# Start-up loads split over two DMA queues, start-up conversions reordered, and more weight-residual work moved from the vector engine to GpSimd

A Trainium2 kernel in raw Bass, reviewed for correctness before it was run.

## The reference

~~~python
import jax, jax.numpy as jnp
from jax import lax
import numpy as np
D_MODEL = 1024
BATCH = 1
SEQ = 256
DEPTH = 2
ATTN_GROUPS = ((128, 1), (512, 4), (2048, 16))
N_GROUPS = 3
ATTN_HEADS = 8
ATTN_HEAD_DIM = 128
ATTN_WIDTH = ATTN_HEADS * ATTN_HEAD_DIM
RET_HEADS = 4
RET_KEY_DIM = 256
RET_VAL_DIM = 512
RET_QK_WIDTH = RET_HEADS * RET_KEY_DIM
RET_V_WIDTH = RET_HEADS * RET_VAL_DIM
RET_CHUNK = 128
ROPE_BASE = 10000.0
D_FF = 2816
CONV_WIDTH = 3
PLE_DIM = 256
MAX_POS_OFFSET = 4096
IN_SIZES = (N_GROUPS * 3 * ATTN_WIDTH, RET_QK_WIDTH, RET_QK_WIDTH, RET_V_WIDTH, RET_V_WIDTH, D_MODEL, D_MODEL)
N_IN = sum(IN_SIZES)
DN_ALPHA = (2 * DEPTH) ** 0.25
DN_BETA = (8 * DEPTH) ** -0.25
LN_EPS = 1e-5
GN_EPS = 1e-6
kernel_name = 'hybrid_dilated_attn_retention_convffn_deepnorm'
def layer_norm(x, g, b):
    xf = x.astype(jnp.float32)
    mu = xf.mean(-1, keepdims=True)
    var = jnp.square(xf - mu).mean(-1, keepdims=True)
    return ((xf - mu) * lax.rsqrt(var + LN_EPS) * g + b).astype(x.dtype)
def dilated_window_attention(q, k, v, window, dilation):
    b, s, h, dh = q.shape
    span = window // dilation
    blk = span
    sub_len = -(-s // dilation)
    sub_len = -(-sub_len // blk) * blk
    s_pad = sub_len * dilation
    nb = sub_len // blk
    def to_blocks(t):
        t = jnp.pad(t.astype(jnp.float32), ((0, 0), (0, s_pad - s), (0, 0), (0, 0)))
        t = t.reshape(b, sub_len, dilation, h, dh).transpose(0, 2, 3, 1, 4)
        return t.reshape(b, dilation, h, nb, blk, dh)
    def with_prev(t):
        prev = jnp.pad(t, ((0, 0), (0, 0), (0, 0), (1, 0), (0, 0), (0, 0)))[:, :, :, :-1]
        return jnp.concatenate([prev, t], axis=4)
    qb = to_blocks(q)
    kc = with_prev(to_blocks(k))
    vc = with_prev(to_blocks(v))
    scores = jnp.einsum('brhnqd,brhnkd->brhnqk', qb, kc) * (dh ** -0.5)
    q_idx = jnp.arange(blk)[:, None] + blk
    k_idx = jnp.arange(2 * blk)[None, :]
    dist = q_idx - k_idx
    band = (dist >= 0) & (dist <= span)
    valid = (jnp.arange(nb)[:, None, None] * blk + k_idx[None] - blk) >= 0
    mask = band[None] & valid
    scores = jnp.where(mask, scores, -jnp.inf)
    m = scores.max(-1, keepdims=True)
    pr = jnp.exp(scores - m)
    denom = pr.sum(-1, keepdims=True)
    out = jnp.einsum('brhnqk,brhnkd->brhnqd', pr, vc) / denom
    lse = (m + jnp.log(denom))[..., 0]
    out = out.reshape(b, dilation, h, sub_len, dh).transpose(0, 3, 1, 2, 4).reshape(b, s_pad, h, dh)[:, :s]
    lse = lse.reshape(b, dilation, h, sub_len).transpose(0, 3, 1, 2).reshape(b, s_pad, h)[:, :s]
    return out, lse
def rotary(t, positions):
    half = t.shape[-1] // 2
    freq = jnp.power(ROPE_BASE, -jnp.arange(half, dtype=jnp.float32) / half)
    ang = positions.astype(jnp.float32)[:, :, None, None] * freq
    cos, sin = jnp.cos(ang), jnp.sin(ang)
    t1, t2 = t[..., :half], t[..., half:]
    return jnp.concatenate([t1 * cos - t2 * sin, t1 * sin + t2 * cos], axis=-1)
def chunkwise_retention(q, k, v, positions):
    b, s, h, dk = q.shape
    dv = v.shape[-1]
    c = RET_CHUNK
    nc = s // c
    q = rotary(q.astype(jnp.float32), positions)
    k = rotary(k.astype(jnp.float32), positions) * (dk ** -0.5)
    v = v.astype(jnp.float32)
    log_gamma = jnp.log1p(-jnp.exp2(-5.0 - jnp.arange(h, dtype=jnp.float32)))
    idx = jnp.arange(c, dtype=jnp.float32)
    rel = idx[:, None] - idx[None, :]
    intra_decay = jnp.where(rel >= 0, jnp.exp(log_gamma[:, None, None] * jnp.maximum(rel, 0.0)), 0.0)
    query_decay = jnp.exp(log_gamma[:, None] * (idx + 1.0))[:, :, None]
    key_decay = jnp.exp(log_gamma[:, None] * (c - 1.0 - idx))[:, :, None]
    chunk_decay = jnp.exp(log_gamma * c)[:, None, None]
    def chunks(t):
        return t.reshape(b, nc, c, h, t.shape[-1]).transpose(1, 0, 3, 2, 4)
    def step(state, qkv):
        qc, kc, vc = qkv
        inner = jnp.einsum('bhqk,bhkv->bhqv', jnp.einsum('bhqd,bhkd->bhqk', qc, kc) * intra_decay, vc)
        cross = jnp.einsum('bhqd,bhdv->bhqv', qc, state) * query_decay
        state = chunk_decay * state + jnp.einsum('bhkd,bhkv->bhdv', kc, vc * key_decay)
        return state, inner + cross
    state0 = jnp.zeros((b, h, dk, dv), jnp.float32)
    _, out = lax.scan(step, state0, (chunks(q), chunks(k), chunks(v)))
    return out.transpose(1, 0, 3, 2, 4).reshape(b, s, h, dv)
def head_group_norm(y, g, bias):
    b, s, h, dv = y.shape
    mu = y.mean(-1, keepdims=True)
    var = jnp.square(y - mu).mean(-1, keepdims=True)
    y = (y - mu) * lax.rsqrt(var + GN_EPS)
    return y.reshape(b, s, h * dv) * g + bias
def token_mixer(x, positions, w_in, w_attn_proj, w_ret_proj, ret_gn_g, ret_gn_b, w_out):
    b, s, _ = x.shape
    proj = x @ w_in
    offsets = [int(o) for o in np.cumsum(IN_SIZES)[:-1]]
    attn_qkv, ret_q, ret_k, ret_v, ret_g, gate_a, gate_r = jnp.split(proj, offsets, axis=-1)
    attn_qkv = attn_qkv.reshape(b, s, N_GROUPS, 3, ATTN_HEADS, ATTN_HEAD_DIM)
    outs, lses = [], []
    for gi, (window, dilation) in enumerate(ATTN_GROUPS):
        o, l = dilated_window_attention(attn_qkv[:, :, gi, 0], attn_qkv[:, :, gi, 1], attn_qkv[:, :, gi, 2], window, dilation)
        outs.append(o)
        lses.append(l)
    weights = jax.nn.softmax(jnp.stack(lses, 0), axis=0)[..., None]
    attn = (weights * jnp.stack(outs, 0)).sum(0).reshape(b, s, ATTN_WIDTH).astype(x.dtype)
    ret = chunkwise_retention(ret_q.reshape(b, s, RET_HEADS, RET_KEY_DIM), ret_k.reshape(b, s, RET_HEADS, RET_KEY_DIM), ret_v.reshape(b, s, RET_HEADS, RET_VAL_DIM), positions)
    ret = head_group_norm(ret, ret_gn_g, ret_gn_b)
    ret = (jax.nn.silu(ret_g.astype(jnp.float32)) * ret).astype(x.dtype)
    merged = jax.nn.sigmoid(gate_a) * (attn @ w_attn_proj) + jax.nn.sigmoid(gate_r) * (ret @ w_ret_proj)
    return merged @ w_out
def conv_ffn(x, w_up, conv_w, conv_b, w_down):
    h = x @ w_up
    h = lax.conv_general_dilated(h, conv_w[:, None, :].astype(h.dtype), window_strides=(1,), padding=((CONV_WIDTH - 1, 0),), dimension_numbers=('NWC', 'WIO', 'NWC'), feature_group_count=h.shape[-1]) + conv_b
    gate, up = jnp.split(h, 2, axis=-1)
    return (jax.nn.gelu(gate) * up) @ w_down
def setup_inputs(seed: int = 0) -> dict:
    key = jax.random.key(seed)
    ks = jax.random.split(key, 20)
    f32 = jnp.float32
    def nrm(k, shape, scale):
        return jax.random.normal(k, shape, f32) * scale
    x = nrm(ks[0], (BATCH, SEQ, D_MODEL), 1.0)
    p = nrm(ks[1], (DEPTH, BATCH, SEQ, PLE_DIM), 1.0)
    offset = jax.random.randint(ks[2], (BATCH, 1), 0, MAX_POS_OFFSET, dtype=jnp.int32)
    positions = offset + jnp.arange(SEQ, dtype=jnp.int32)[None, :]
    w_in = nrm(ks[3], (DEPTH, D_MODEL, N_IN), D_MODEL ** -0.5)
    w_attn_proj = nrm(ks[4], (DEPTH, ATTN_WIDTH, D_MODEL), ATTN_WIDTH ** -0.5)
    w_ret_proj = nrm(ks[5], (DEPTH, RET_V_WIDTH, D_MODEL), RET_V_WIDTH ** -0.5)
    ret_gn_g = 1.0 + nrm(ks[6], (DEPTH, RET_V_WIDTH), 0.02)
    ret_gn_b = nrm(ks[7], (DEPTH, RET_V_WIDTH), 0.02)
    w_out = nrm(ks[8], (DEPTH, D_MODEL, D_MODEL), D_MODEL ** -0.5 * DN_BETA)
    ln1_g = 1.0 + nrm(ks[9], (DEPTH, D_MODEL), 0.02)
    ln1_b = nrm(ks[10], (DEPTH, D_MODEL), 0.02)
    w_up = nrm(ks[11], (DEPTH, D_MODEL, 2 * D_FF), D_MODEL ** -0.5)
    conv_w = nrm(ks[12], (DEPTH, CONV_WIDTH, 2 * D_FF), CONV_WIDTH ** -0.5)
    conv_b = nrm(ks[13], (DEPTH, 2 * D_FF), 0.02)
    w_down = nrm(ks[14], (DEPTH, D_FF, D_MODEL), D_FF ** -0.5 * DN_BETA)
    w_ple_gate = nrm(ks[15], (DEPTH, D_MODEL, D_MODEL), D_MODEL ** -0.5)
    w_ple_proj = nrm(ks[16], (DEPTH, PLE_DIM, D_MODEL), PLE_DIM ** -0.5 * DN_BETA)
    ln2_g = 1.0 + nrm(ks[17], (DEPTH, D_MODEL), 0.02)
    ln2_b = nrm(ks[18], (DEPTH, D_MODEL), 0.02)
    return {'x': x, 'p': p, 'positions': positions, 'w_in': w_in, 'w_attn_proj': w_attn_proj, 'w_ret_proj': w_ret_proj, 'ret_gn_g': ret_gn_g, 'ret_gn_b': ret_gn_b, 'w_out': w_out, 'ln1_g': ln1_g, 'ln1_b': ln1_b, 'w_up': w_up, 'conv_w': conv_w, 'conv_b': conv_b, 'w_down': w_down, 'w_ple_gate': w_ple_gate, 'w_ple_proj': w_ple_proj, 'ln2_g': ln2_g, 'ln2_b': ln2_b}
def reference(x, p, positions, w_in, w_attn_proj, w_ret_proj, ret_gn_g, ret_gn_b, w_out, ln1_g, ln1_b, w_up, conv_w, conv_b, w_down, w_ple_gate, w_ple_proj, ln2_g, ln2_b):
    for i in range(DEPTH):
        mix = token_mixer(x, positions, w_in[i], w_attn_proj[i], w_ret_proj[i], ret_gn_g[i], ret_gn_b[i], w_out[i])
        x = layer_norm(DN_ALPHA * x + mix, ln1_g[i], ln1_b[i])
        ple = jax.nn.sigmoid(x @ w_ple_gate[i]) * (p[i] @ w_ple_proj[i])
        x = layer_norm(DN_ALPHA * x + conv_ffn(x, w_up[i], conv_w[i], conv_b[i], w_down[i]) + ple, ln2_g[i], ln2_b[i])
    return x
_drawn_inputs = setup_inputs
def setup_inputs(seed=0):
    import zlib
    import numpy as np
    out = dict(_drawn_inputs(seed))
    spreads = {}
    factors = {'ret_gn_g': 8.0, 'ret_gn_b': 8.0, 'conv_b': 6.12}
    for name, (base, spread) in spreads.items():
        noise = np.random.default_rng([zlib.crc32(name.encode()), seed]).standard_normal(out[name].shape)
        drawn = base * np.exp(spread * noise) if base else spread * noise
        out[name] = __import__('jax').numpy.asarray(drawn.astype(out[name].dtype))
    for name, factor in factors.items():
        out[name] = (out[name] * factor).astype(out[name].dtype)
    return out
~~~

## The kernel before

This version passed the check below.

Parts that the change does not touch are left out, as marked.

~~~python
from contextlib import ExitStack
import concourse.bass as bass
import numpy as np
from concourse import mybir
F32 = mybir.dt.float32
F32R = mybir.dt.float32r
I32 = mybir.dt.int32
ACT = mybir.ActivationFunctionType
ALU = mybir.AluOpType
AX = mybir.AxisListType
P = 128
D = 1024
SEQ = 256
DEPTH = 2
TT = SEQ // P
KT = D // P
HEADS = 8
GROUPS = ((128, 1), (512, 4), (2048, 16))
NG = len(GROUPS)
RH = 4
RV = 512
D_FF = 2816
PLE = 256
ALPHA = (2 * DEPTH) ** 0.25
LN_EPS = 1e-5
GN_EPS = 1e-6
ATT_SCALE = float(P) ** -0.5
RET_SCALE = 256.0 ** -0.5
MASKED = -1e30
CH = 256
CE = KT * CH
RING = 3
# ... lines 33 to 35 left out
NJ = 4
C_MIX = 15
C_MERGE = NJ * C_MIX
C_PLE = C_MERGE + 6 * NJ
NF = D_FF // CH
C_MLP = C_PLE + 6
C_LAYER = C_MLP + 3 * NF
assert C_LAYER % RING == 0 and C_MERGE % RING == 0 and C_PLE % RING == 0 and C_MLP % RING == 0
CE_PLE = 2 * 512 + 2 * SEQ
USES = (20 + 4 + 2 + NF, 20 + 4 + 2 + NF, 20 + 4 + 2, 4 + 4 + 2)
U_MERGE = (20, 20, 20, 4)
U_PLE = (24, 24, 24, 8)
U_MLP = (26, 26, 26, 10)
NB = 2 * D_FF // P
PC_CW, PC_CB = 0, 3 * NB
PC_GG = PC_CB + NB
PC_GB = PC_GG + 16
PC_LN = PC_GB + 16
NPC = PC_LN + 4 * KT
CC_MASK = 0
CC_DEC = CC_MASK + NG * 256
CC_ID = CC_DEC + RH * 256
CC_FREQ = CC_ID + P
NCC = CC_FREQ + 1
TWO_PI = 2.0 * np.pi
# ... lines 61 to 63 left out
ROUND = 12582912.0
PI_IN = 3.1415925
def program(nc, x, xT, positions, w_in, w_attn_proj, w_ret_proj, w_out, w_up, w_down,
            w_ple_gate, ple_operands, ln_rows, feature_params, constants, out):
    ctx = ExitStack()
    with ctx:
        def sb(name, shape, dt=F32):
            return ctx.enter_context(nc.sbuf_tensor(name, shape, dt))
        def sem(name):
            return ctx.enter_context(nc.semaphore(name))
# ... lines 74 to 76 left out
        X = sb("X", [P, TT, D])
# ... lines 78 to 84 left out
        mid_lo = sb("mid_lo", [P, 2, 2, SEQ], F32R)
        const = sb("const", [P, NCC])
        feat = sb("feat", [P, NPC])
        cosT = sb("cosT", [P, SEQ])
# ... lines 89 to 113 left out
        Y = view(2048, (TT, D))
        xT_f = view(4096, (KT, SEQ))
        ple = view(6144, (TT, D))
        sig = view(8192, (2, 512))
# ... lines 118 to 122 left out
        ple_sig = view(12808, (512,))
        mask = const[:, CC_MASK:CC_DEC].rearrange("p (g k) -> p g k", g=NG)
        decay = const[:, CC_DEC:CC_ID].rearrange("p (h k) -> p h k", h=RH)
        ident = const[:, CC_ID:CC_ID + P]
        st_gn = stat[:, 0:12]
        mv_gn = stat[:, 12:16].rearrange("p (t s) -> p t s", t=TT)
# ... lines 129 to 131 left out
        mv_ln = stat[:, 44:48].rearrange("p (t s) -> p t s", t=TT)
        ve_ln = stat[:, 48:50]
        rs_ln = stat[:, 50:52]
        neg_max = stat[:, 52:54]
        row_sum = stat[:, 54:56]
        row_inv = stat[:, 56:58]
        row_max = stat[:, 58:60]
        half_neg = stat[:, 60:62]
        bank = [ctx.enter_context(nc.psum_tensor(f"bank{i}", [P, 512], F32)) for i in range(4)]
        acc = [ctx.enter_context(nc.psum_tensor(f"acc{i}", [P, 512], F32)) for i in range(4)]
        raw_loaded = [sem(f"raw_loaded{s}") for s in range(RING)]
        hi_ready = sem("hi_ready")
        lo_ready = sem("lo_ready")
        chunk_done = sem("chunk_done")
        bank_read = [sem(f"bank_read{i}") for i in range(4)]
        const_in, angle_in, x_in, feat_in, rows_in, stored = (sem(n) for n in (
            "const_in", "angle_in", "x_in", "feat_in", "rows_in", "stored"))
        xT_in = [sem(f"xT_in{t}") for t in range(TT)]
        angle_step, rotary_ready = sem("angle_step"), sem("rotary_ready")
        exponent_set, zeros_set, hpad_zeroed = sem("exponent_set"), sem("zeros_set"), sem("hpad_zeroed")
# ... lines 152 to 164 left out
        acc_part_done = sem("acc_part_done")
        ln_sum, ln_stats, ln_mean_var, ln_var_eps, ln_rstd, ln_y = (sem(n) for n in (
            "ln_sum", "ln_stats", "ln_mean_var", "ln_var_eps", "ln_rstd", "ln_y"))
        lnT_done = sem("lnT_done")
        xT_f_ready = [sem(f"xT_f_ready{h}") for h in range(2)]
        x_by_g = [sem(f"x_by_g{t}") for t in range(TT)]
        x_updated = [sem(f"x_updated{t}") for t in range(TT)]
        x_scaled, residual_ready = sem("x_scaled"), sem("residual_ready")
        ple_ready = sem("ple_ready")
        h_in, conv_first, conv_ready, gelu_ready = sem("h_in"), sem("conv_first"), sem("conv_ready"), sem("gelu_ready")
        block = ctx.enter_context(nc.Block())
        @block.sync
        def _(sp):
            def load(c0, c, src, width=CE):
                s = c % RING
                dst = raw[:, s, 0:width]
                if len(src.shape) == 3:
                    dst = dst.rearrange("p (k n) -> p k n", k=src.shape[1])
                sp.wait_ge(lo_ready, c0 + c + 1)
                sp.dma_start(dst, src).then_inc(raw_loaded[s], 16)
            def part(w, l, k0, nk, n0, n):
                v = w.rearrange("l (k p) n -> l p k n", p=P)
                return v[bass.ds(l, 1), :, bass.ds(k0, nk), bass.ds(n0, n)].rearrange("l p k n -> (l p) k n")
            with sp.Fori(0, DEPTH) as l:
                with sp.Fori(0, NJ) as j:
                    c0 = sp.snap(l * C_LAYER + j * C_MIX)
                    load(c0, 0, part(w_in, l, 0, KT, j * RV + RV0, CH))
                    for c in range(6):
                        load(c0, 1 + c, part(w_in, l, 0, KT, j * CH + (3 * (c // 2) + c % 2) * D, CH))
                    load(c0, 7, part(w_in, l, 0, KT, j * CH + RQ0, CH))
                    load(c0, 8, part(w_in, l, 0, KT, j * CH + RK0, CH))
                    load(c0, 9, part(w_in, l, 0, KT, j * RV + RV0 + CH, CH))
                    for g in range(NG):
                        load(c0, 10 + g, part(w_in, l, 0, KT, j * CH + (3 * g + 2) * D, CH))
                    for u in range(2):
                        load(c0, 13 + u, part(w_in, l, 0, KT, j * RV + RG0 + u * CH, CH))
                c0 = sp.snap(l * C_LAYER + C_MERGE)
                load(c0, 0, part(w_in, l, 0, KT, GA0, CH))
                load(c0, 1, part(w_in, l, 0, KT, GR0, CH))
                load(c0, 2, part(w_ret_proj, l, 0, KT, 0, CH))
                load(c0, 3, part(w_ret_proj, l, KT, KT, 0, CH))
                load(c0, 4, part(w_attn_proj, l, 0, KT, 0, CH))
                with sp.Fori(0, NJ - 2) as j:
                    c0 = sp.snap(l * C_LAYER + C_MERGE + j * 6)
                    load(c0, 5, part(w_in, l, 0, KT, j * CH + GA0 + CH, CH))
                    load(c0, 6, part(w_out, l, j * 2, 2, 0, D))
                    load(c0, 7, part(w_in, l, 0, KT, j * CH + GR0 + CH, CH))
                    load(c0, 8, part(w_ret_proj, l, 0, KT, j * CH + CH, CH))
                    load(c0, 9, part(w_ret_proj, l, KT, KT, j * CH + CH, CH))
                    load(c0, 10, part(w_attn_proj, l, 0, KT, j * CH + CH, CH))
                c0 = sp.snap(l * C_LAYER + C_PLE)
                load(c0, -7, part(w_in, l, 0, KT, GA0 + (NJ - 1) * CH, CH))
                load(c0, -6, part(w_in, l, 0, KT, GR0 + (NJ - 1) * CH, CH))
# ... lines 218 to 224 left out
                for j in range(NJ):
                    load(c0, 2 + j, part(w_ple_gate, l, 0, KT, j * CH, CH))
                c0 = sp.snap(l * C_LAYER + C_MLP)
                load(c0, 0, part(w_up, l, 0, KT, 0, CH))
                load(c0, 1, part(w_up, l, 0, KT, D_FF, CH))
                with sp.Fori(0, NF - 1) as i:
                    c0 = sp.snap(l * C_LAYER + C_MLP + i * 3)
                    load(c0, 2, part(w_up, l, 0, KT, i * CH + CH, CH))
                    load(c0, 3, part(w_up, l, 0, KT, i * CH + D_FF + CH, CH))
                    load(c0, 4, part(w_down, l, i * 2, 2, 0, D))
                c0 = sp.snap(l * C_LAYER + C_MLP + 3 * NF)
                load(c0, -1, part(w_down, l, 2 * NF - 2, 2, 0, D))
            for t in range(TT):
                sp.wait_ge(x_updated[t], 2 * DEPTH + 1)
                sp.dma_start(out[t * P:(t + 1) * P, :], X[:, t, :]).then_inc(stored, 16)
            sp.wait_ge(stored, 16 * TT)
        @block.scalar
        def _(act):
            def to_hi(c0, r0, c):
                s = c % RING
                act.wait_ge(raw_loaded[s], r0 + 16 * (c // RING + 1))
                act.wait_ge(chunk_done, c0 + c + 1)
                nc.scalar.activation(w_hi[:, s, :], raw[:, s, :], ACT.Copy).then_inc(hi_ready, 1)
            def copy_out(c0, c, b, dst, scale=1.0, func=ACT.Copy):
                src = bank[b][:, :]
                if len(dst.shape) == 3:
                    src = src.rearrange("p (a b) -> p a b", a=dst.shape[1])
                act.wait_ge(chunk_done, c0 + c + 1 + RING)
                nc.scalar.activation(dst, src, func, scale=scale).then_inc(bank_read[b], 1)
            def x_high(n, w, t):
                g0, b0 = PC_LN + 2 * w * KT, PC_LN + (2 * w + 1) * KT
                act.wait_ge(lnT_done, n * 4 + 2 * t + 2)
                for k in range(4, 8):
                    ins = nc.scalar.activation(xT_f[:, k, t * P:(t + 1) * P], acc[2 * t + 1][:, (k - 4) * P:(k - 3) * P],
                                               ACT.Identity, scale=feat[:, g0 + k:g0 + k + 1],
                                               bias=feat[:, b0 + k:b0 + k + 1])
                ins.then_inc(xT_f_ready[1], 1)
                for h in range(2):
                    act.wait_ge(xT_f_ready[h], n * TT + t + 1)
                    v = (slice(None), slice(4 * h, 4 * h + 4), slice(t * P, (t + 1) * P))
                    nc.scalar.activation(xT_hi[v], xT_f[v], ACT.Copy).then_inc(xT_hi_ready, 1)
            act.dma_start(sinT[:, :].bitcast(I32), positions.rearrange("a t -> (a t)").partition_broadcast(P))\
               .then_inc(angle_in, 16)
            act.dma_start(const[:, CC_ID:NCC], constants[:, CC_ID:NCC]).then_inc(angle_in, 16)
            for t in range(TT):
                act.dma_start(xT_f[:, :, t * P:(t + 1) * P],
                              xT.rearrange("(k p) t -> p k t", p=P)[:, :, t * P:(t + 1) * P]).then_inc(xT_in[t], 16)
            to_hi(0, 0, 0)
            for t in range(TT):
                for h in range(2):
                    v = (slice(None), slice(4 * h, 4 * h + 4), slice(t * P, (t + 1) * P))
                    act.wait_ge(xT_in[t], 16)
                    nc.scalar.activation(xT_hi[v], xT_f[v], ACT.Copy).then_inc(xT_hi_ready, 1)
            to_hi(0, 0, 1)
            act.dma_start(const[:, 0:CC_ID], constants[:, 0:CC_ID]).then_inc(const_in, 16)
            act.dma_start(X[:, :, :], x.rearrange("(t p) n -> p t n", p=P)).then_inc(x_in, 16)
            act.wait_ge(angle_step, 10)
            nc.scalar.activation(sinT[:, :], sinT[:, :], ACT.Sin).then_inc(rotary_ready, 1)
            nc.scalar.activation(cosT[:, :], cosT[:, :], ACT.Sin).then_inc(rotary_ready, 1)
            with act.Fori(0, DEPTH) as l:
                n2 = act.snap(l * 2)
                act.wait_ge(xT_lo_ready, n2 * 4 + 4)
                act.dma_start(feat[:, :], feature_params[bass.ds(l, 1), :, :].rearrange("l p n -> (l p) n"))\
                   .then_inc(feat_in, 16)
                for t in range(TT):
                    act.wait_ge(x_updated[t], n2 + 1)
                with act.Fori(0, NJ) as j:
                    it = act.snap(l * NJ + j)
                    it2 = act.snap(it * 2)
                    c0 = act.snap(l * C_LAYER + j * C_MIX)
                    r0 = act.snap(l * (16 * C_LAYER // RING) + j * (16 * C_MIX // RING))
                    def exp(a):
                        act.wait_ge(neg_max_ready, it2 + a + 1)
                        nc.scalar.activation(prob[:, 0:384], prob[:, 0:384], ACT.Exp, bias=neg_max[:, 0:1],
                                             accum_out=row_sum[:, 0:1])
                        nc.scalar.activation(prob[:, 384:1152], prob[:, 384:1152], ACT.Exp, bias=neg_max[:, 1:2],
                                             accum_out=row_sum[:, 1:2]).then_inc(exp_done, 1)
# ... lines 302 to 306 left out
                    for c in range(C_MIX):
                        to_hi(c0, r0, c + 2)
                        if c in (0, 9):
                            u = c // 9
# ... lines 311 to 348 left out
                for c in range(5):
                    to_hi(c0, r0, c + 2)
                    if c < 2:
                        copy_out(c0, c, c, sig[:, c, :], func=ACT.Sigmoid)
                mid_high(nm + 1)
                with act.Fori(0, NJ - 2) as j:
                    c0 = act.snap(l * C_LAYER + C_MERGE + j * 6)
                    r0 = act.snap(l * (16 * C_LAYER // RING) + 16 * C_MERGE // RING + j * 32)
                    nm = act.snap(l * (NJ + NF) + j)
                    for c in range(5, 11):
                        to_hi(c0, r0, c + 2)
                        if c == 5:
                            copy_out(c0, 5, 0, sig[:, 0, :], func=ACT.Sigmoid)
                        if c == 7:
                            copy_out(c0, 7, 1, sig[:, 1, :], func=ACT.Sigmoid)
                    mid_high(nm + 2)
                c0 = act.snap(l * C_LAYER + C_PLE)
                r0 = act.snap(l * (16 * C_LAYER // RING) + 16 * C_PLE // RING)
                for c in range(-7, -1):
                    to_hi(c0, r0, c + 2)
                    if c in (-7, -6):
                        copy_out(c0, c, c + 7, sig[:, c + 7, :], func=ACT.Sigmoid)
                mid_high(l * (NJ + NF) + NJ, slot=1)
                to_hi(c0, r0, 1)
                to_hi(c0, r0, 2)
                for u in range(2):
                    act.wait_ge(chunk_done, c0 + u + 1 + RING)
                    for t in range(TT):
                        nc.scalar.activation(ple[:, t, u * 512:(u + 1) * 512], bank[2 * u + t][:, :],
                                             ACT.Copy).then_inc(bank_read[2 * u + t], 1)
                    x_high(n2, 0, u)
                to_hi(c0, r0, 3)
                for j in range(NJ):
                    to_hi(c0, r0, 4 + j)
                    if j:
                        act.wait_ge(ple_ready, l * NJ + j)
                    copy_out(c0, 2 + j, j, ple_sig, func=ACT.Sigmoid)
                for t in range(TT):
                    act.wait_ge(x_updated[t], n2 + 2)
                act.dma_start(ln_gb, ln_rows[bass.ds(l, 1), 2 * D:4 * D].rearrange("l n -> (l n)")
                              .partition_broadcast(P).rearrange("p (r n) -> p r n", r=2)).then_inc(rows_in, 16)
# ... lines 390 to 405 left out
                nm = act.snap(l * (NJ + NF) + NJ)
                to_hi(c0, r0, 2)
                take_h(c0, 0, 0, nm, 0)
                gelu(act.snap(l * NF))
                take_h(c0, 1, 1, nm, 0)
                with act.Fori(0, NF - 1) as i:
                    c0 = act.snap(l * C_LAYER + C_MLP + i * 3)
                    r0 = act.snap(l * (16 * C_LAYER // RING) + 16 * C_MLP // RING + i * 16)
                    next_turn = act.snap(l * NF + i + 1)
                    nm = act.snap(l * (NJ + NF) + NJ + i)
                    to_hi(c0, r0, 3)
                    to_hi(c0, r0, 4)
                    mid_high(nm + 1)
                    take_h(c0, 2, 0, nm + 1, i + 1)
                    to_hi(c0, r0, 5)
                    gelu(next_turn)
                    take_h(c0, 3, 1, nm + 1, i + 1)
                mid_high(l * (NJ + NF) + (NJ + NF), slot=1)
                with act.If(DEPTH - 1 - l):
                    c0 = act.snap(l * C_LAYER + C_LAYER)
                    r0 = act.snap(l * (16 * C_LAYER // RING) + 16 * C_LAYER // RING)
                    to_hi(c0, r0, 0)
                    to_hi(c0, r0, 1)
                    for t in range(TT):
                        x_high(n2 + 1, 1, t)
        @block.vector
        def _(dve):
            def to_lo(c0, c):
                s = c % RING
                dve.wait_ge(hi_ready, c0 + c + 1)
                nc.vector.tensor_tensor(w_lo[:, s, :], raw[:, s, :], w_hi[:, s, :].bitcast(F32),
                                        ALU.subtract).then_inc(lo_ready, 1)
            def mid_low(n, slot):
                dve.wait_ge(mid_hi_ready, n)
# ... lines 440 to 453 left out
            def mean_and_variance(n, t):
# ... lines 455 to 457 left out
                dve.wait_ge(ln_mean_var, n * TT + t + 1)
                nc.vector.tensor_scalar(ve_ln[:, t:t + 1], mv_ln[:, t, 1:2], LN_EPS, None, ALU.add)\
                  .then_inc(ln_var_eps, 1)
            def normalised(n, t):
                dve.wait_ge(ln_rstd, n * TT + t + 1)
                nc.vector.tensor_scalar(Y[:, t, :], Y[:, t, :], mv_ln[:, t, 0:1], rs_ln[:, t:t + 1],
                                        ALU.subtract, ALU.mult).then_inc(ln_y, 1)
            def layer_norm_start(n, c_end):
# ... lines 466 to 472 left out
                mean_and_variance(n, 1)
            def x_low(m, t):
                for h in range(2):
                    dve.wait_ge(xT_hi_ready, m * 4 + 2 * t + h + 1)
                    v = (slice(None), slice(4 * h, 4 * h + 4), slice(t * P, (t + 1) * P))
                    nc.vector.tensor_tensor(xT_lo[v], xT_f[v], xT_hi[v].bitcast(F32), ALU.subtract)\
                      .then_inc(xT_lo_ready, 1)
            def x_transposed(n, w, t):
                g0, b0 = PC_LN + 2 * w * KT, PC_LN + (2 * w + 1) * KT
                dve.wait_ge(lnT_done, n * 4 + 2 * t + 1)
                for k in range(4):
                    ins = nc.vector.tensor_scalar(xT_f[:, k, t * P:(t + 1) * P], acc[2 * t][:, k * P:(k + 1) * P],
                                                  feat[:, g0 + k:g0 + k + 1], feat[:, b0 + k:b0 + k + 1],
                                                  ALU.mult, ALU.add)
                ins.then_inc(xT_f_ready[0], 1)
            def second_tile(n, rows):
# ... lines 489 to 492 left out
                nc.vector.tensor_tensor(X[:, 1, :], X[:, 1, :], ln_gb[:, 1, :], ALU.add).then_inc(x_updated[1], 1)
            nc.vector.memset(stat[:, 64:65], 0.0).then_inc(lo_ready, RING)
            nc.vector.memset(stat[:, 65:66], 0.0).then_inc(chunk_done, RING)
            for b in range(4):
                nc.vector.memset(stat[:, 66 + b:67 + b], 0.0).then_inc(bank_read[b], 1)
            nc.vector.memset(stat[:, 70:71], 0.0).then_inc(attn_lo_ready, 2)
            nc.vector.memset(stat[:, 71:72], 0.0).then_inc(ret_affine, 1)
            nc.vector.memset(stat[:, 72:73], 0.0).then_inc(ret_hi_ready, 1)
            for t in range(TT):
                nc.vector.memset(stat[:, 78 + t:79 + t], 0.0).then_inc(x_updated[t], 1)
            nc.vector.memset(zero_r[:, :].bitcast(F32), 0.0).then_inc(zeros_set, 1)
            steps = [0]
            def angle(ins):
                steps[0] += 1
                ins.then_inc(angle_step, 1)
                dve.wait_ge(angle_step, steps[0])
            ang, turns = rope_c[:, 0, :], rope_c[:, 1, :]
            dve.wait_ge(angle_in, 32)
            angle(nc.vector.tensor_copy(cosT[:, :], sinT[:, :].bitcast(I32)))
            angle(nc.vector.tensor_scalar(ang, cosT[:, :], const[:, CC_FREQ:CC_FREQ + 1], None, ALU.mult))
            angle(nc.vector.tensor_scalar(turns, ang, 1.0 / TWO_PI, ROUND, ALU.mult, ALU.add))
            angle(nc.vector.tensor_scalar(turns, turns, ROUND, None, ALU.subtract))
            for part_of_2pi in (C1, C2, C3):
                angle(nc.vector.scalar_tensor_tensor(out=ang, in0=turns, scalar=-part_of_2pi, in1=ang,
                                                     op0=ALU.mult, op1=ALU.add))
            angle(nc.vector.tensor_scalar(sinT[:, :], ang, PI_IN, -PI_IN, ALU.min, ALU.max))
            angle(nc.vector.scalar_tensor_tensor(out=turns, in0=sinT[:, :], scalar=-1.0, in1=sinT[:, :],
                                                 op0=ALU.mult, op1=ALU.max))
            angle(nc.vector.tensor_scalar(cosT[:, :], turns, -1.0, TWO_PI / 4, ALU.mult, ALU.add))
            to_lo(0, 0)
            x_low(0, 0)
            x_low(0, 1)
            to_lo(0, 1)
            with dve.Fori(0, DEPTH) as l:
                with dve.Fori(0, NJ) as j:
                    it = dve.snap(l * NJ + j)
                    it2 = dve.snap(it * 2)
                    c0 = dve.snap(l * C_LAYER + j * C_MIX)
                    def rotate(i):
                        b = i + 1
                        src = bank[b]
                        dve.wait_ge(chunk_done, c0 + 7 + i + 1 + RING)
                        if i == 0:
                            dve.wait_ge(rotary_ready, 2)
                            dve.wait_ge(ret_hi_ready, it + 1)
                        for h in range(2):
                            nc.vector.tensor_tensor(rope_c[:, h, :], src[:, h * SEQ:(h + 1) * SEQ], cosT[:, :], ALU.mult)
                        nc.vector.tensor_tensor(rope_s[:, 0, :], src[:, 0:SEQ], sinT[:, :], ALU.mult)\
                          .then_inc(rope_products, 1)
                        nc.vector.tensor_tensor(rope_s[:, 1, :], src[:, SEQ:2 * SEQ], sinT[:, :], ALU.mult)\
                          .then_inc(bank_read[b], 1)
                        dve.wait_ge(bank_read[b], l * USES[b] + j * 5 + 2 + 2)
                        nc.vector.tensor_tensor(roped[:, i, 0, :], rope_c[:, 0, :], rope_s[:, 1, :], ALU.subtract)
                        nc.vector.tensor_tensor(roped[:, i, 1, :], rope_s[:, 0, :], rope_c[:, 1, :], ALU.add)\
# ... lines 547 to 572 left out
                    for c in range(C_MIX):
                        if c == 0:
                            dve.wait_ge(lo_ready, c0 + 2 + RING)
                        to_lo(c0, c + 2)
                        if c == 7:
                            rotate(0)
# ... lines 579 to 626 left out
                    dve.wait_ge(chunk_done, c0 + cs[0] + 1 + RING)
                    nc.vector.tensor_tensor(prod_r, sig[:, 1, :], bank[2][:, :], ALU.mult).then_inc(bank_read[2], 1)
                    dve.wait_ge(chunk_done, c0 + cs[1] + 1 + RING)
                    nc.vector.tensor_tensor(prod_a, sig[:, 0, :], bank[3][:, :], ALU.mult).then_inc(bank_read[3], 1)
                    dve.wait_ge(bank_read[3], l * USES[3] + j + (U_MERGE[3] + 2))
                    nc.vector.tensor_tensor(mid, prod_r.rearrange("p (a b) -> p a b", a=2),
                                            prod_a.rearrange("p (a b) -> p a b", a=2), ALU.add).then_inc(mid_ready, 1)
                    mid_low(nm, slot)
                c0 = dve.snap(l * C_LAYER + C_MERGE)
                for c in range(5):
                    to_lo(c0, c + 2)
                merge(c0, (3, 4), 0, l * (NJ + NF) + 1)
                with dve.Fori(0, NJ - 2) as j:
                    c0 = dve.snap(l * C_LAYER + C_MERGE + j * 6)
                    for c in range(5, 11):
                        to_lo(c0, c + 2)
                    merge(c0, (9, 10), j + 1, l * (NJ + NF) + j + 2)
                c0 = dve.snap(l * C_LAYER + C_PLE)
                n2 = dve.snap(l * 2)
                for c in range(-7, -1):
                    if c == -2:
                        merge(c0, (-4, -3), NJ - 1, l * (NJ + NF) + NJ, slot=1)
                    to_lo(c0, c + 2)
                to_lo(c0, 1)
                layer_norm_start(n2, c0)
                x_transposed(n2, 0, 0)
                normalised(n2, 1)
                x_low(n2 + 1, 0)
                x_transposed(n2, 0, 1)
                x_low(n2 + 1, 1)
                dve.wait_ge(lo_ready, c0 + 3 + RING)
                to_lo(c0, 3)
                second_tile(n2, l * 32 + 16)
                nc.vector.memset(hpad[:, :, 0:2], 0.0).then_inc(hpad_zeroed, 1)
                for j in range(NJ):
                    to_lo(c0, 4 + j)
                    dve.wait_ge(bank_read[j], l * USES[j] + (U_PLE[j] + 1 + 2))
                    v = ple[:, :, j * CH:(j + 1) * CH]
                    nc.vector.tensor_tensor(v, v, ple_sig.rearrange("p (t n) -> p t n", t=TT), ALU.mult)\
                      .then_inc(ple_ready, 1)
                def taps(half, turn, i):
                    dve.wait_ge(bank_read[half], turn + (l * (USES[half] - NF) + (U_MLP[half] + 2)))
                    for tap in (1, 0):
                        for b in range(2):
                            blk = half * (NB // 2) + b
                            ins = nc.vector.scalar_tensor_tensor(
                                out=conv[:, 2 * half + b, :], in0=hpad[:, 2 * half + b, tap:tap + SEQ],
# ... lines 674 to 680 left out
                    dve.wait_ge(conv_ready, 2 * turn + 2)
                    dve.wait_ge(gelu_ready, turn + 1)
                    nc.vector.tensor_tensor(mid, conv[:, 0:2, :], conv[:, 2:4, :], ALU.mult).then_inc(mid_ready, 1)
                    mid_low(nm, slot)
                c0 = dve.snap(l * C_LAYER + C_MLP)
                to_lo(c0, 2)
                turn = dve.snap(l * NF)
                dve.wait_ge(hpad_zeroed, l + 1)
                taps(0, turn, 0)
                taps(1, turn, 0)
                with dve.Fori(0, NF - 1) as i:
                    c0 = dve.snap(l * C_LAYER + C_MLP + i * 3)
                    turn = dve.snap(l * NF + i)
                    nm = dve.snap(l * (NJ + NF) + NJ + i)
                    to_lo(c0, 3)
                    to_lo(c0, 4)
                    gated(turn, nm + 1)
                    next_turn = dve.snap(turn + 1)
                    taps(0, next_turn, i + 1)
                    to_lo(c0, 5)
                    taps(1, next_turn, i + 1)
                gated(l * NF + (NF - 1), l * (NJ + NF) + (NJ + NF), slot=1)
                c0 = dve.snap(l * C_LAYER + C_LAYER)
                with dve.If(DEPTH - 1 - l):
                    to_lo(c0, 0)
                layer_norm_start(n2 + 1, c0)
                with dve.If(DEPTH - 1 - l):
                    x_transposed(n2 + 1, 1, 0)
                normalised(n2 + 1, 1)
                with dve.If(DEPTH - 1 - l):
                    x_low(n2 + 2, 0)
                    x_transposed(n2 + 1, 1, 1)
                    x_low(n2 + 2, 1)
                second_tile(n2 + 1, l * 32 + 32)
        @block.gpsimd
        def _(pool):
            nc.gpsimd.memset(half_neg, -0.5).then_inc(exponent_set, 1)
            pool.wait_ge(exponent_set, 1)
            pool.wait_ge(x_in, 16)
            def to_lo(c0, c):
                s = c % RING
                pool.wait_ge(hi_ready, c0 + c + 1)
                nc.gpsimd.tensor_tensor(w_lo[:, s, :], raw[:, s, :], w_hi[:, s, :].bitcast(F32),
                                        ALU.subtract).then_inc(lo_ready, 1)
            def rstd(n):
                for t in range(TT):
                    pool.wait_ge(ln_var_eps, n * TT + t + 1)
                    nc.gpsimd.tensor_tensor(rs_ln[:, t:t + 1], ve_ln[:, t:t + 1], half_neg[:, 0:1], ALU.pow)\
                      .then_inc(ln_rstd, 1)
            def update_x(n, rows):
                pool.wait_ge(rows_in, rows)
                pool.wait_ge(ln_y, n * TT + 1)
                nc.gpsimd.tensor_tensor(X[:, 0, :], Y[:, 0, :], ln_gb[:, 0, :], ALU.mult).then_inc(x_by_g[0], 1)
                pool.wait_ge(x_by_g[0], n + 1)
                nc.gpsimd.tensor_tensor(X[:, 0, :], X[:, 0, :], ln_gb[:, 1, :], ALU.add).then_inc(x_updated[0], 1)
            with pool.Fori(0, DEPTH) as l:
                n2 = pool.snap(l * 2)
                for t in range(TT):
                    pool.wait_ge(x_updated[t], n2 + 1)
                nc.gpsimd.tensor_tensor(stat[:, 76:77], half_neg[:, 0:1], half_neg[:, 1:2], ALU.add)
                nc.gpsimd.tensor_scalar(X[:, :, :], X[:, :, :], ALPHA, 0.0, ALU.mult, ALU.add).then_inc(residual_ready, 1)
                with pool.Fori(0, NJ) as j:
                    pool.wait_ge(gn_var_eps, l * NJ + j + 1)
                    nc.gpsimd.tensor_tensor(rs_gn, ve_gn, half_neg, ALU.pow).then_inc(gn_rstd, 1)
                rstd(n2)
                to_lo(pool.snap(l * C_LAYER + C_PLE), 2)
                update_x(n2, l * 32 + 16)
                for t in range(TT):
                    pool.wait_ge(x_updated[t], n2 + 2)
                nc.gpsimd.tensor_tensor(stat[:, 77:78], half_neg[:, 0:1], half_neg[:, 1:2], ALU.add)
                nc.gpsimd.tensor_scalar(X[:, :, :], X[:, :, :], ALPHA, 0.0, ALU.mult, ALU.add).then_inc(x_scaled, 1)
                pool.wait_ge(x_scaled, l + 1)
                pool.wait_ge(ple_ready, l * NJ + NJ)
                nc.gpsimd.tensor_tensor(X[:, :, :], X[:, :, :], ple, ALU.add).then_inc(residual_ready, 1)
                rstd(n2 + 1)
                with pool.If(DEPTH - 1 - l):
                    to_lo(pool.snap(l * C_LAYER + C_LAYER), 1)
                update_x(n2 + 1, l * 32 + 32)
        @block.tensor
        def _(pe):
            mm = nc.tensor.matmul
            def split_product(dst, st_hi, st_lo, mv_hi, mv_lo, start, stop):
                mm(dst, st_hi, mv_hi, start=start, stop=False)
                mm(dst, st_hi, mv_lo, start=False, stop=False)
                return mm(dst, st_lo, mv_hi, start=False, stop=stop)
            def weights_ready(c0, c):
                pe.wait_ge(lo_ready, c0 + c + 1 + RING)
            def transposed(c0, c, b, src_hi, src_lo, k0=0, start=True, stop=True):
                weights_ready(c0, c)
                s = c % RING
                for m in range(2):
                    for k in range(KT):
                        o = k * CH + m * P
                        ins = split_product(bank[b][:, m * SEQ:(m + 1) * SEQ], w_hi[:, s, o:o + P], w_lo[:, s, o:o + P],
                                            src_hi[:, k0 + k, :], src_lo[:, k0 + k, :],
                                            start and k == 0, stop and k == KT - 1 and (start or m == 1))
                ins.then_inc(chunk_done, 1)
            def by_token(c0, c, b, m=None):
                weights_ready(c0, c)
                s = c % RING
# ... lines 781 to 806 left out
            def transpose_y(n, t):
                pe.wait_ge(ln_y, n * TT + t + 1)
                for k in range(KT):
                    ins = nc.tensor.transpose(acc[2 * t + k // 4][:, (k % 4) * P:(k % 4 + 1) * P],
                                              Y[:, t, k * P:(k + 1) * P], ident)
                    if k % 4 == 3:
                        ins.then_inc(lnT_done, 1)
            with pe.Fori(0, DEPTH) as l:
                with pe.Fori(0, NJ) as j:
                    it = pe.snap(l * NJ + j)
                    it2 = pe.snap(it * 2)
# ... lines 818 to 840 left out
                    for c in range(C_MIX):
# ... lines 842 to 852 left out
                        if c == 10:
                            pe.wait_ge(angle_in, 32)
                            pe.wait_ge(roped_ready, it2 + 2)
                            for h in range(2):
# ... lines 857 to 904 left out
                mixers(c0, 2, 0)
                with pe.Fori(0, NJ - 2) as j:
                    c0 = pe.snap(l * C_LAYER + C_MERGE + j * 6)
                    gate(c0, 5, 0, j + 1)
                    from_mid(c0, 6, l * (NJ + NF) + j + 1)
                    gate(c0, 7, 1, j + 1)
                    mixers(c0, 8, j + 1)
                c0 = pe.snap(l * C_LAYER + C_PLE)
                gate(c0, -7, 0, NJ - 1)
                gate(c0, -6, 1, NJ - 1)
# ... lines 915 to 941 left out
                up(c0, 1, 1, 0)
                with pe.Fori(0, NF - 1) as i:
                    c0 = pe.snap(l * C_LAYER + C_MLP + i * 3)
                    up(c0, 2, 0, i + 1)
# ... lines 946 to 948 left out
                from_mid(c0, -1, l * (NJ + NF) + (NJ + NF), slot=1, last=True)
                with pe.If(DEPTH - 1 - l):
                    for t in range(TT):
                        transpose_y(l * 2 + 1, t)
def constant_table():
    t = np.zeros((P, NCC), np.float64)
    q = np.arange(P)[:, None]
    k = np.arange(2 * P)[None, :]
# ... lines 957 to 961 left out
    for h in range(RH):
        log_gamma = np.log1p(-2.0 ** (-5.0 - h))
        t[:, CC_DEC + h * 256:CC_DEC + (h + 1) * 256] = np.where(
            rel >= 0, np.exp(log_gamma * np.maximum(rel, 0)), 0.0) * RET_SCALE
    t[:, CC_ID:CC_ID + P] = np.eye(P)
    t = t.astype(np.float32)
    t[:, CC_FREQ] = np.power(np.float32(10000.0), -np.arange(P, dtype=np.float32) / np.float32(P))
    return t
def kernel(**inputs):
# ... lines 971 to 973 left out
    def by_feature(v):
        return v.reshape(DEPTH, -1, P).transpose(0, 2, 1)
    feature_params = np.concatenate(
        [by_feature(a["conv_w"][:, i]) for i in range(3)] +
        [by_feature(a[n]) for n in ("conv_b", "ret_gn_g", "ret_gn_b", "ln1_g", "ln1_b", "ln2_g", "ln2_b")], axis=2)
    wp = a["w_ple_proj"].reshape(DEPTH, 2, P, 2, 512).transpose(0, 3, 2, 1, 4).reshape(DEPTH, 2, P, 1024)
    pt = a["p"].reshape(DEPTH, SEQ, 2, P).transpose(0, 3, 2, 1).reshape(DEPTH, 1, P, 2 * SEQ)
    arrays = {
        "x": a["x"].reshape(SEQ, D), "xT": a["x"].reshape(SEQ, D).T, "positions": a["positions"],
        "w_in": a["w_in"], "w_attn_proj": a["w_attn_proj"], "w_ret_proj": a["w_ret_proj"], "w_out": a["w_out"],
        "w_up": a["w_up"], "w_down": a["w_down"], "w_ple_gate": a["w_ple_gate"],
        "ple_operands": np.concatenate([wp, np.repeat(pt, 2, axis=1)], axis=3),
        "ln_rows": np.concatenate([a["ln1_g"], a["ln1_b"], a["ln2_g"], a["ln2_b"]], axis=1),
        "feature_params": feature_params, "constants": constant_table(),
    }
    arrays = {n: np.ascontiguousarray(v) for n, v in arrays.items()}
    nc = _bacc.Bacc("TRN2", target_bir_lowering=False, num_devices=1, dynamic_dma_scratch_size=1024)
    aps = [nc.dram_tensor(n, v.shape, mybir.dt.from_np(v.dtype), kind="ExternalInput").ap() for n, v in arrays.items()]
    out = nc.dram_tensor("out", (SEQ, D), F32, kind="ExternalOutput").ap()
# ... lines 993 to 996 left out
~~~

## The change

The change shortens the start of the kernel and the two layer-norm boundaries. At the start, the sync queue fetches the identity/frequency constants and the first token tile of `xT` beside the scalar queue's loads, and the first tile is converted before the first weight chunk. At each layer norm, GpSimd takes over the low-part subtraction that the vector engine used to do just before its statistics, so the vector engine reaches the norm sooner. A new wait in GpSimd's `to_lo` keeps the `lo_ready` increments in chunk order.

~~~diff
--- before.py
+++ after.py
@@ -184,8 +184,10 @@
                 sp.dma_start(dst, src).then_inc(raw_loaded[s], 16)
             def part(w, l, k0, nk, n0, n):
                 v = w.rearrange("l (k p) n -> l p k n", p=P)
                 return v[bass.ds(l, 1), :, bass.ds(k0, nk), bass.ds(n0, n)].rearrange("l p k n -> (l p) k n")
+            sp.dma_start(const[:, CC_ID:NCC], constants[:, CC_ID:NCC]).then_inc(angle_in, 16)
+            sp.dma_start(xT_f[:, :, 0:P], xT.rearrange("(k p) t -> p k t", p=P)[:, :, 0:P]).then_inc(xT_in[0], 16)
             with sp.Fori(0, DEPTH) as l:
                 with sp.Fori(0, NJ) as j:
                     c0 = sp.snap(l * C_LAYER + j * C_MIX)
                     load(c0, 0, part(w_in, l, 0, KT, j * RV + RV0, CH))
@@ -264,18 +266,18 @@
                     v = (slice(None), slice(4 * h, 4 * h + 4), slice(t * P, (t + 1) * P))
                     nc.scalar.activation(xT_hi[v], xT_f[v], ACT.Copy).then_inc(xT_hi_ready, 1)
             act.dma_start(sinT[:, :].bitcast(I32), positions.rearrange("a t -> (a t)").partition_broadcast(P))\
                .then_inc(angle_in, 16)
-            act.dma_start(const[:, CC_ID:NCC], constants[:, CC_ID:NCC]).then_inc(angle_in, 16)
             for t in range(TT):
-                act.dma_start(xT_f[:, :, t * P:(t + 1) * P],
-                              xT.rearrange("(k p) t -> p k t", p=P)[:, :, t * P:(t + 1) * P]).then_inc(xT_in[t], 16)
-            to_hi(0, 0, 0)
-            for t in range(TT):
+                act.wait_ge(xT_in[t], 16)
+                if t == 0:
+                    act.dma_start(xT_f[:, :, P:SEQ], xT.rearrange("(k p) t -> p k t", p=P)[:, :, P:SEQ])\
+                       .then_inc(xT_in[1], 16)
                 for h in range(2):
                     v = (slice(None), slice(4 * h, 4 * h + 4), slice(t * P, (t + 1) * P))
-                    act.wait_ge(xT_in[t], 16)
                     nc.scalar.activation(xT_hi[v], xT_f[v], ACT.Copy).then_inc(xT_hi_ready, 1)
+                if t == 0:
+                    to_hi(0, 0, 0)
             to_hi(0, 0, 1)
             act.dma_start(const[:, 0:CC_ID], constants[:, 0:CC_ID]).then_inc(const_in, 16)
             act.dma_start(X[:, :, :], x.rearrange("(t p) n -> p t n", p=P)).then_inc(x_in, 16)
             act.wait_ge(angle_step, 10)
@@ -518,10 +520,10 @@
             angle(nc.vector.tensor_scalar(sinT[:, :], ang, PI_IN, -PI_IN, ALU.min, ALU.max))
             angle(nc.vector.scalar_tensor_tensor(out=turns, in0=sinT[:, :], scalar=-1.0, in1=sinT[:, :],
                                                  op0=ALU.mult, op1=ALU.max))
             angle(nc.vector.tensor_scalar(cosT[:, :], turns, -1.0, TWO_PI / 4, ALU.mult, ALU.add))
+            x_low(0, 0)
             to_lo(0, 0)
-            x_low(0, 0)
             x_low(0, 1)
             to_lo(0, 1)
             with dve.Fori(0, DEPTH) as l:
                 with dve.Fori(0, NJ) as j:
@@ -646,9 +648,8 @@
                 for c in range(-7, -1):
                     if c == -2:
                         merge(c0, (-4, -3), NJ - 1, l * (NJ + NF) + NJ, slot=1)
                     to_lo(c0, c + 2)
-                to_lo(c0, 1)
                 layer_norm_start(n2, c0)
                 x_transposed(n2, 0, 0)
                 normalised(n2, 1)
                 x_low(n2 + 1, 0)
@@ -700,10 +701,8 @@
                     to_lo(c0, 5)
                     taps(1, next_turn, i + 1)
                 gated(l * NF + (NF - 1), l * (NJ + NF) + (NJ + NF), slot=1)
                 c0 = dve.snap(l * C_LAYER + C_LAYER)
-                with dve.If(DEPTH - 1 - l):
-                    to_lo(c0, 0)
                 layer_norm_start(n2 + 1, c0)
                 with dve.If(DEPTH - 1 - l):
                     x_transposed(n2 + 1, 1, 0)
                 normalised(n2 + 1, 1)
@@ -718,16 +717,16 @@
             pool.wait_ge(exponent_set, 1)
             pool.wait_ge(x_in, 16)
             def to_lo(c0, c):
                 s = c % RING
+                pool.wait_ge(lo_ready, c0 + c + RING)
                 pool.wait_ge(hi_ready, c0 + c + 1)
                 nc.gpsimd.tensor_tensor(w_lo[:, s, :], raw[:, s, :], w_hi[:, s, :].bitcast(F32),
                                         ALU.subtract).then_inc(lo_ready, 1)
-            def rstd(n):
-                for t in range(TT):
-                    pool.wait_ge(ln_var_eps, n * TT + t + 1)
-                    nc.gpsimd.tensor_tensor(rs_ln[:, t:t + 1], ve_ln[:, t:t + 1], half_neg[:, 0:1], ALU.pow)\
-                      .then_inc(ln_rstd, 1)
+            def rstd(n, t):
+                pool.wait_ge(ln_var_eps, n * TT + t + 1)
+                nc.gpsimd.tensor_tensor(rs_ln[:, t:t + 1], ve_ln[:, t:t + 1], half_neg[:, 0:1], ALU.pow)\
+                  .then_inc(ln_rstd, 1)
             def update_x(n, rows):
                 pool.wait_ge(rows_in, rows)
                 pool.wait_ge(ln_y, n * TT + 1)
                 nc.gpsimd.tensor_tensor(X[:, 0, :], Y[:, 0, :], ln_gb[:, 0, :], ALU.mult).then_inc(x_by_g[0], 1)
@@ -741,21 +740,28 @@
                 nc.gpsimd.tensor_scalar(X[:, :, :], X[:, :, :], ALPHA, 0.0, ALU.mult, ALU.add).then_inc(residual_ready, 1)
                 with pool.Fori(0, NJ) as j:
                     pool.wait_ge(gn_var_eps, l * NJ + j + 1)
                     nc.gpsimd.tensor_tensor(rs_gn, ve_gn, half_neg, ALU.pow).then_inc(gn_rstd, 1)
-                rstd(n2)
-                to_lo(pool.snap(l * C_LAYER + C_PLE), 2)
+                c0 = pool.snap(l * C_LAYER + C_PLE)
+                to_lo(c0, 1)
+                for t in range(TT):
+                    rstd(n2, t)
+                to_lo(c0, 2)
                 update_x(n2, l * 32 + 16)
                 for t in range(TT):
                     pool.wait_ge(x_updated[t], n2 + 2)
                 nc.gpsimd.tensor_tensor(stat[:, 77:78], half_neg[:, 0:1], half_neg[:, 1:2], ALU.add)
                 nc.gpsimd.tensor_scalar(X[:, :, :], X[:, :, :], ALPHA, 0.0, ALU.mult, ALU.add).then_inc(x_scaled, 1)
                 pool.wait_ge(x_scaled, l + 1)
                 pool.wait_ge(ple_ready, l * NJ + NJ)
                 nc.gpsimd.tensor_tensor(X[:, :, :], X[:, :, :], ple, ALU.add).then_inc(residual_ready, 1)
-                rstd(n2 + 1)
+                c0 = pool.snap(l * C_LAYER + C_LAYER)
                 with pool.If(DEPTH - 1 - l):
-                    to_lo(pool.snap(l * C_LAYER + C_LAYER), 1)
+                    to_lo(c0, 0)
+                for t in range(TT):
+                    rstd(n2 + 1, t)
+                with pool.If(DEPTH - 1 - l):
+                    to_lo(c0, 1)
                 update_x(n2 + 1, l * 32 + 32)
         @block.tensor
         def _(pe):
             mm = nc.tensor.matmul
~~~

## The check

The check is the build for the chip, then a run in the instruction-level simulator with its race detector on. The run must end, and the outputs must be finite and agree with the reference within bounds. The ways it can end:

A. it passes
B. a data race: two accesses to the same memory (SBUF, PSUM or DRAM) that nothing orders, a PSUM bank conflict among them
C. a semaphore race: a wait that different increments can meet, or an increment or clear that is not ordered with a wait and can change what the wait sees
D. deadlock or hang: instructions wait on each other for ever, whether the build finds the cycle, the simulator stops, or the run times out
E. NaN or inf turns up in an output or on the way
F. wrong values: finite, but they differ from the reference by more than the check allows
G. a read of memory that was never written or still holds another tile's data, or an access out of bounds
H. the build refuses the kernel: no space, an operand or instruction that the hardware rules do not allow, or a check of the builder such as low-precision accumulation
I. the chip stops the program with an error

## The review, before the run

**`lo_ready`, now shared more widely by two engines (highest risk).** The seed is RING = 3, so chunk n's increment brings the count to n + 4, and the count before it is n + 3.

At C_PLE the vector loop `range(-7, -1)` does chunks -5 to 0, and GpSimd then does 1 and 2. The vector engine resumes with `dve.wait_ge(lo_ready, c0 + 3 + RING)` before chunk 3. GpSimd's new `pool.wait_ge(lo_ready, c0 + c + RING)` needs c0 + 4 for chunk 1, which is exactly chunk 0's increment by the vector engine. For chunk 2 it needs c0 + 5, its own previous increment. So no two increments are concurrent, and no wait can be met by the wrong one.

At the layer boundary the last vector chunk is `to_lo(c0, 5)` with i = NF-2, which is 3·NF-1, or C_LAYER-1. GpSimd's chunk 0 waits for C_LAYER + 3, which is that increment. After chunks 0 and 1 the vector engine waits at `if c == 0: dve.wait_ge(lo_ready, c0 + 2 + RING)`. Both GpSimd calls sit in `pool.If(DEPTH - 1 - l)`, matching the scalar engine's guard, so neither runs in the last layer.

**`raw`, `w_hi`, `w_lo` slots.** GpSimd waits `hi_ready >= c0 + c + 1`. The scalar engine raised that only after `raw_loaded` and after `chunk_done >= c0 + c + 1`, which means chunk c-3 has left the PE. The overwrite of `w_lo` is therefore ordered. The reload of the slot, `load(c0, 4)`, waits for c0 + 5, which is GpSimd's chunk 1. The vector engine's chunk 4 in slot 1 follows the PE's chunk 1 through `hi_ready`. Safe.

**Ordering lost by removing vector work.**
- At C_PLE nothing stood between `to_lo(c0, 0)` and the removed `to_lo(c0, 1)`, so the PE learns as much as before about vector progress.
- At the boundary, chunk 0's increment no longer implies the final `gated` is finished. The PE needs that `mid` for `from_mid(c0, -1, ...)` anyway. The scalar engine re-enters the layer behind `xT_lo_ready` and `x_updated`.
- The vector engine no longer waits for the scalar engine's `to_hi` of those chunks. `mid_low` already waits for `mid_hi_ready`, and the `to_hi` calls after it touch only `raw` and `w_hi`.

**Deadlock.** GpSimd's `to_lo(c0, 1)` now precedes `rstd(n2, 0)`. It needs the scalar `to_hi` of chunk 1, which needs the PE's chunk -2 and a load. None of these needs a layer-norm result. At the boundary `to_lo(c0, 0)` needs chunk -3 done, again before the norm. Chunk 1 stays behind both `rstd` calls, as before.

**Start-up.** `angle_in` gets 16 from the scalar queue and 16 from sync. Both consumers wait for 32, the full total, so the order of arrival does not matter. `xT_in[0]` and `xT_in[1]` each have one producer and one wait of 16.

The sync DMA writes `xT_f` columns 0:P and the scalar one P:SEQ, so they are disjoint. Scalar reads of tile 0 beside the tile 1 transfer were already possible before.

The scalar order is tile 0, chunk 0, tile 1, chunk 1. The vector order `x_low(0, 0)`, `to_lo(0, 0)`, `x_low(0, 1)`, `to_lo(0, 1)` follows it. Sync's first three loads pass on the seed, and its two new DMAs wait for nothing.

**PSUM, shapes, numerics.** No PSUM access changes. The GpSimd subtraction uses the same operands and dtypes as the one it already ran. The tail of `raw` beyond `CE_PLE` = 1536 holds earlier finite weights, as before. `rstd(n, t)` is called for both t, so `ln_rstd` still rises by two per norm.

**Least trust.** The hidden body of `layer_norm_start` could have leaned on the removed `hi_ready` wait. Its accumulator input comes from PE work that already follows `mid_high` and `mid_low`, so such a dependence looks unlikely. The two-queue `angle_in` comes second.

A 0.88, B 0.04, C 0.03, D 0.02, E 0.005, F 0.01, G 0.005, H 0.005, I 0.005

Forecast: A

## The result

The version passed the check.

## Which parts matter

Each of these was run through the same check:

- the change without its part at lines 188 to 188 (from `with sp.Fori(0, DEPTH) as l:`) of the kernel before: deadlocked ("DeadlockException: Deadlock detected! / simulate(): machine quiescent with 15 timeline(s) still parked — deadlock: /   core 0 I-1278: parked on SemWait { wait: SyncWait { sync_type: semaphore, id: 111, ant_name: Some("angle_in"), wait_mode: sem_ge_imm, wait_value: Some(32), wait_reg: None }, receive_overhead_ns: 7 }")
- the change without its part at lines 268 to 523 (from `act.dma_start(const[:, CC_ID:NCC], constants[:, CC_ID:NCC]).then_inc(a`) of the kernel before: failed with a data race ("RaceCondition: Single-core race (core 0) / WRITE(const) without proper synchronization with prior op WRITE(const) that updates angle_in to 16, but this WRITE only waited on angle_in >= 0. Both are SDMA packets (numbered per (queue, engine) ring, over the whole run, in the order their producers registered them): prior is packets on HWDGE queue of SP (qSPDynamicHW) engines 0,1,2,3,4,5,6,7,8,9,10,11,12,13,14,15 (#0 on engine 0); current is packets on HWDGE queue of Activation (qActDynamicHW) engines 0,1,2,3,4,5,6,7,8,9,10,11,12,13,14,15 (#1 on engine 0): di")

## Why

The version passed. The two part-out runs cover only the start-up hunks. What follows on the GpSimd hunks rests on the code and on the pass of the whole.

**`lo_ready` at C_PLE.** The seed is 3, so chunk n's increment brings the count to n + 4.
- The vector loop `range(-7, -1)` ends with chunk 0, which brings the count to c0 + 4.
- GpSimd's `pool.wait_ge(lo_ready, c0 + c + RING)` asks c0 + 4 for chunk 1 and c0 + 5 for chunk 2.
- The vector engine resumes at `dve.wait_ge(lo_ready, c0 + 3 + RING)`, c0 + 6, which is chunk 2's increment.

The increments therefore form one chain in chunk order, across both engines.

Before the change, GpSimd's first subtraction here came after `rstd(n2)`. That waits for `ln_var_eps`, which the vector engine raises after its own `to_lo(c0, 1)`. Chunk 1 now comes before `rstd`, so that order is gone and the new wait replaces it.

Without the wait, GpSimd needs only `hi_ready`. Its chunk 1 could raise the count from c0 + 3 to c0 + 4 while the vector engine is still on chunk 0. The PE's `weights_ready` for chunk 0 and the sync queue's `load(c0, 3)` both wait for exactly c0 + 4. One would read an unfinished `w_lo` slot, and the other would refill a `raw` slot still being read. This variant was not run.

**`lo_ready` at the layer boundary.** The last vector chunk is `to_lo(c0, 5)` at i = NF - 2, chunk C_LAYER - 1, which brings the count to C_LAYER + 3. GpSimd waits for that before chunk 0. The next layer's `if c == 0:` wait asks c0 + 5, chunk 1's increment. The guards `DEPTH - 1 - l` match on the scalar engine and GpSimd.

**Slots.** The scalar engine raises `hi_ready` for chunk c only after `act.wait_ge(chunk_done, c0 + c + 1)`, which chunk c - 3 meets. Whichever engine writes `w_lo` is ordered behind the PE's last read of that slot.

**No cycle through the norm.** In GpSimd's code `to_lo(c0, 1)` now stands before `rstd(n2, t)`. It needs the scalar `to_hi` of chunk 1, which needs chunk -2 done, and the vector engine's chunk 0. The vector engine issues chunk 0 before `layer_norm_start`, so none of this waits for `rstd`.

**Start-up.** `angle_in` needs 32: 16 from the positions load on the scalar queue and 16 from the constants load on sync. With the sync loads left out, the run deadlocked with an instruction parked on `angle_in`, `wait_value: Some(32)`.

No cycle is needed for that: one of the two producers is absent, so the count stops at 16. The parked wait is almost surely the vector engine's. It stands before the first `to_lo`, and the PE's own wait at `c == 10` comes after chunks that need those increments. `xT_in[0]` would have had no producer either.

With the edits at lines 268 to 523 left out, the sync and scalar queues both loaded `const[:, CC_ID:NCC]`. The detector reported `WRITE(const) without proper synchronization` between the two queues. The finished change moves the load, so at start-up each loaded column range of `const` and each `xT_f` tile is written by one DMA.

**Not settled.** That second run reverted the scalar edits together with the swap of `x_low(0, 0)` and `to_lo(0, 0)`, so it says nothing about the swap alone. By the code the old vector order would only wait longer, because the printed start-up scalar code never waits for `xT_lo_ready`.

## On a chip

Whether the change saves time is open, since no timing is shown. The Trainium skill's SBUF page says that a VectorE instruction with two SBUF inputs and a GpSimd instruction that reads SBUF take a shared port exclusively, and its GPSIMD page puts a two-input elementwise operation at about half VectorE's speed, so the subtractions moved to GpSimd may cost more than they relieve.

## The review in hindsight

The forecast of a pass was right. The deciding step was the arithmetic on `lo_ready`: "GpSimd's new `pool.wait_ge(lo_ready, c0 + c + RING)` needs c0 + 4 for chunk 1, which is exactly chunk 0's increment by the vector engine." The review did the same at the layer boundary, where it identified chunk C_LAYER - 1 as the last vector chunk.

It also closed the start-up question by counting 16 from each queue against the waits for 32. The run without the sync loads agrees with that count.

It did not say which older order the new wait replaces. Previously `rstd` and `ln_var_eps` kept GpSimd behind the vector engine at C_PLE. Naming that would have shown why the added line is needed and not merely harmless. The conclusion does not depend on it.

## What to carry to other kernels

When a load moves from one queue to another, check the new issue and the removal of the old one together: here the new part left out gave a deadlock on a count of 32, and the old load left in gave a write race between two queues. Where two DMAs in flight together share a semaphore, wait for the full total; the Trainium skill's page on DMA bandwidth and descriptors warns that a smaller count can be met by the other transfer's completions. When work that raises a shared counter moves to another engine, recount the chain of increments across both engines, and find what ordered them before the move.
